# A change to a kernel

A Trainium2 kernel in Tile. Each change is traced through the code before it is run; then its result is given, and at the end why.

## The inputs

From the reference program:

~~~python
D_MODEL = 1024
BATCH = 1
SEQ = 256
DEPTH = 1
CHUNK = 64
Q_BLOCK = 128
HEAD_DIM = 64
D_MIX = D_MODEL
SB_HEADS = 8
SB_WIDTH = SB_HEADS * HEAD_DIM
RW_WIDTH = D_MIX - SB_WIDTH
RW_HEADS = RW_WIDTH // HEAD_DIM
DECAY_LORA = 64
AAA_LORA = 64
GATE_LORA = 128
RW_PROJ = 3 * RW_WIDTH + DECAY_LORA + AAA_LORA + GATE_LORA
PROJ_WIDTH = 3 * SB_WIDTH + RW_PROJ
D_FF = 2816
FFN_HALF = 0.5
RMS_EPS = 1e-6
LNX_EPS = 64e-5
GRID_W = 64
CTX_LEN = 256
EPS = 1e-6
N_HEADS = 8
HEAD_DIM_2 = D_MODEL // 16
QK_W = N_HEADS * 2 * HEAD_DIM_2
V_W = N_HEADS * 2 * HEAD_DIM_2
ATTN_SCALE = HEAD_DIM_2 ** -0.5
ROT_FREQS = HEAD_DIM_2 // 4
ROPE_BASE = 10000.0
LAMBDA_STD = 0.1
F_GROUPS = 4
F_GROUP_DIM = D_MODEL // 8
F_W = F_GROUPS * F_GROUP_DIM
Q_OFF = 0
K_OFF = Q_OFF + QK_W
V_OFF = K_OFF + QK_W
F_OFF = V_OFF + V_W
GA_OFF = F_OFF + F_W
GF_OFF = GA_OFF + D_MODEL
PROJ_W = GF_OFF + D_MODEL
N_GROUPS = 4
EXPERTS_PER_GROUP = 4
N_EXPERTS = N_GROUPS * EXPERTS_PER_GROUP
def setup_inputs(seed=0):
    out = dict(first_inputs(seed))
    for name, value in second_inputs(seed + 1).items():
        if name != "x":
            out[name + "_2"] = value
    return out
def setup_inputs(seed=0):
    import zlib
    import numpy as np
    out = dict(_drawn_inputs(seed))
    spreads = {}
    factors = {'sb_q_norm': 3.624,
     'sb_k_norm': 3.914,
     'rw_w2': 5.597,
     'rw_a0': 3.681,
     'rw_k_k': 4.615,
     'rw_k_a': 3.308,
     'rw_ln_w': 3.91,
     'rw_ln_b': 8.0,
     'norm_ffn2': 3.319,
     'b_mod_2': 3.524,
     'norm1_g_2': 8.0,
     'norm2_g_2': 6.545,
     'lam_q1_2': 64.0,
     'lam_k1_2': 64.0,
     'lam_q2_2': 5.192,
     'lam_k2_2': 4.702,
     'subln_g_2': 8.0,
     'b_router_group_2': 8.0,
     'b_router_expert_2': 8.0,
     'final_g_2': 8.106}
    for name, (base, spread) in spreads.items():
        noise = np.random.default_rng([zlib.crc32(name.encode()), seed]).standard_normal(out[name].shape)
        drawn = base * np.exp(spread * noise) if base else spread * noise
        out[name] = __import__('jax').numpy.asarray(drawn.astype(out[name].dtype))
    for name, factor in factors.items():
        out[name] = (out[name] * factor).astype(out[name].dtype)
    return out
~~~

## The kernel

This version passes the check below. Parts that the changes do not touch are left out, as marked.

~~~python
import itertools
import math
from contextlib import ExitStack
import numpy as np
import concourse.bass as bass
import concourse.tile as tile
from concourse import mybir
F32 = mybir.dt.float32
F32R = mybir.dt.float32r
I32 = mybir.dt.int32
AF = mybir.ActivationFunctionType
OP = mybir.AluOpType
AX = mybir.AxisListType
PSUM = bass.MemoryType.PSUM
T, D, FF = 256, 1024, 2816
EPS = 1e-6
KAP = math.exp(-0.5)
BIG = 1024.0
LAM_INIT = 0.8 - 0.6 * math.exp(0.0)
VEC = {}
_n = 0
for _k, _w in (("n1", 8), ("nm", 8), ("n2", 8), ("g1n", 8), ("g2n", 8), ("sbq", 1), ("sbk", 1),
# ... lines 23 to 26 left out
NV = _n
# ... lines 28 to 74 left out
CFG = dict(
# ... lines 76 to 79 left out
    hp=100, hot={"r": 100, "c": 50, "w": 100, "a": 50},
# ... lines 81 to 85 left out
    raw=4, hi=3, fp=1, f0=(1, 0), mi=13, ri=5, hn=(9, 11),
# ... lines 87 to 89 left out
    moe={"4": 4, "xe": 2, "oh": 2, "h": 3, "1": 2, "m": 16}, raws=(5, 4, 4))
class Stop(Exception):
    pass
def body(tc, I, out, dbg=None, stop=None, R=None):
    nc = tc.nc
    es = ExitStack()
    with es:
        try:
            _body(tc, nc, es, I, out, dbg or {}, stop, dict(CFG, **(R or {})))
        except Stop:
            pass
def _body(tc, nc, es, I, out, dbg, stop, R):
    pool = lambda name, bufs, **k: es.enter_context(tc.tile_pool(name=name, bufs=bufs, **k))
# ... lines 103 to 107 left out
    split = hs.enter_context(tc.tile_pool(name="split", bufs=1, reuse_waits="tile"))
    ph = ExitStack()
    es.enter_context(ph)
    PE, ACT, DVE, POOL = nc.tensor, nc.scalar, nc.vector, nc.gpsimd
    P = {"s": "", "tag": {"a": "s", "b": "s", "p": "r", "g": "r"}, "ps": 0, "n": 0, "n2": 0, "busy": False}
    gens, prio = {}, {}
    def phase(name):
        ph.close()
        P["pool"] = ph.enter_context(tc.tile_pool(name=name, bufs=1, reuse_waits="tile"))
        P["psum"] = ph.enter_context(tc.tile_pool(name="ps" + name, bufs=1, space=PSUM, reuse_waits="tile"))
        P["pairs"] = name == "mid"
        P["b"] = R[name]
        return P["pool"]
    def a4(name, dt=F32):
        return P["att"].tile([128, 1024], dt, name=name, tag="a4", bufs=R["att"]["4"])
    def a2(name, dt=F32):
        return P["att"].tile([128, 512], dt, name=name, tag="a2", bufs=R["att"]["2"])
    def alloc(kind, w, name, dt, tag=None):
        if kind == "2" and P.get("ffn2"):
            return a2(name, dt)
        t = (P["tag"].get(P["s"], P["s"]) if tag is None else tag) + kind
        if t not in P["b"]:
            t = kind
        return P["pool"].tile([128, w], dt, name=name, tag="k" + t, bufs=P["b"][t])
    def t4(name, dt=F32, tag=None):
        return alloc("4", 1024, name, dt, tag)
    def t2(name, dt=F32, tag=None):
        return alloc("2", 512, name, dt, tag)
    def t1(name, dt=F32, tag=None):
        return alloc("1", 256, name, dt, tag)
    def sm(name, w=16):
        assert w <= 32
        return alloc("m", 32, name, F32, None)[:, :w]
    def pa(name):
        t = pp.tile([128, 512], F32, name=name, tag="A", bufs=4)
        return t
    def pc(name, t):
        t = P["psum"].tile([128, 1024], F32, name=name, tag=t, bufs=1)
        return t
    def grab(keep=0):
        while len(P["free"]) <= keep:
            yield True
        return P["free"].pop()
    def pc2(name, t=None):
        if t is None:
            P["n2"] += 1
            t = "CD"[P["n2"] % 2]
        if P["pairs"]:
            t = pc(name, t)
            return [t[:, 0:512], t[:, 512:1024]]
        return [P["psum"].tile([128, 512], F32, name=name, tag=f"{t}{n}", bufs=1) for n in range(2)]
    def start(key, g, off=None):
        gens[key], prio[key] = g, None if off is None else tc.cur_priority + off
    def step(key, n=None):
        s0, p0 = P["s"], tc.cur_priority
        P["s"] = key
        if prio[key] is not None:
            tc.cur_priority = prio[key]
        run(gens[key], n)
        P["s"] = s0
        if prio[key] is not None:
            prio[key] = tc.cur_priority
            tc.cur_priority = p0
    def f32(ap):
        return ap.bitcast(F32)
    def dump(name, ap):
        if name in dbg:
            nc.gpsimd.dma_start(dbg[name], ap)
    def tables(name):
        tc.keep_in_program_order(ACT.preload_act_table_set(name + "_and_others"))
    def mark(name):
        if stop == name:
            raise Stop()
    mm = PE.matmul
    def mm3(o, l, r, first, last):
        mm(o, l[0], r[0], start=first, stop=False)
        mm(o, l[0], r[1], start=False, stop=False)
        mm(o, l[1], r[0], start=False, stop=last)
    nraw = [0]
    def raw_tile():
        return st.tile([128, 2048], F32, name="raw", tag="raw", bufs=R["raw"])
    def load_rows(src, k):
        n, i = R["raws"], nraw[0] % sum(R["raws"])
        if i < n[0]:
            raw = P["raw1"].tile([128, 2048], F32, name="rawa", tag="rawa", bufs=n[0])
        elif i < n[0] + n[1]:
            raw = raw_tile()
        else:
            raw = P["raw2"].tile([128, 2048], F32, name="rawb", tag="rawb", bufs=n[2])
        nraw[0] += 1
        nc.sync.dma_start(raw, src.rearrange("(p k) n -> p (k n)", k=k))
        return raw
    def load(src, nk, n, parts=1):
        raw = raw_tile()
        rv, sv = raw[:, :nk * n].rearrange("p (k n) -> p k n", k=nk), src.rearrange("(k p) n -> p k n", p=128)
        m = nk // parts
        for i in range(parts):
            nc.sync.dma_start(rv[:, m * i:m * i + m], sv[:, m * i:m * i + m])
        return raw
    def split_w(raw, i, sub=None, later=False):
        hi, lo = (split.tile([128, 1024], F32R, name=n, tag=n, bufs=R["hi"]) for n in ("hi", "lo"))
        r = raw[:, 1024 * i:1024 * i + 1024]
        with tc.high_priority(R["hp"] if P["ps"] else 1):
            ACT.activation(hi, r, AF.Copy)
            low = lambda: (sub or DVE).tensor_tensor(lo, r, f32(hi), op=OP.subtract)
            if not later:
                low()
        return hi, lo, low
    def picker(hl_, n):
        per = 1024 // n
        def w(k):
            s_ = slice(n * (k % per), n * (k % per) + n)
            return hl_[k // per][0][:, s_], hl_[k // per][1][:, s_]
        return w
    def chunk(src, nk, n):
        raw = load(src, nk, n)
        return picker([split_w(raw, i) for i in range(nk * n // 1024)], n)
    def cols(w, c0, n, k0=0, nk=8):
        return chunk(w[k0 * 128:(k0 + nk) * 128, c0:c0 + n], nk, n)
    def fm256(w, c0, h, l, nk=8, wk=None, ps=None):
        wk = wk() if wk else cols(w, c0, 256, 0, nk)
        ps = pa("pj") if ps is None else ps
        for f in range(2):
            for k in range(nk):
                wh, wl = wk(k)
                s_ = slice(128 * f, 128 * f + 128)
                mm3(ps[:, 256 * f:256 * f + 256], (wh[:, s_], wl[:, s_]), (h(k), l(k)), k == 0, k == nk - 1)
        return ps
# ... lines 236 to 240 left out
        ps = pa("pj")
# ... lines 242 to 250 left out
    def proj_tm_steps(w, c0, h, l, ps):
        for kh in range(2):
# ... lines 253 to 256 left out
            for k in range(4):
                K = 4 * kh + k
# ... lines 259 to 266 left out
    def wait(name):
        return -max(R["w"][name], 0.01)
    def follow(streams, order):
        late = []
        def advance(k):
            P["s"] = k
            p0, off = tc.cur_priority, R["hot"].get(k, 0)
            tc.cur_priority = p0 - off
            c = next(streams[k], None)
            tc.cur_priority += off
            return c is not True
        def retry():
            for k in dict.fromkeys(late):
                while k in late and advance(k):
                    late.remove(k)
# ... lines 282 to 298 left out
    def proj_tm(w, c0, h, l, ps, pre=None):
        for kh in range(2):
            wk = pre[kh]() if pre else cols(w, c0, 512, 4 * kh, 4)
            for k in range(4):
                K = 4 * kh + k
                wh, wl = wk(k)
                for b in range(2):
                    s = slice(128 * b, 128 * b + 128)
                    mm(ps[b], h(K)[:, s], wh, start=K == 0, stop=False)
                    mm(ps[b], h(K)[:, s], wl, start=False, stop=False)
                    mm(ps[b], l(K)[:, s], wh, start=False, stop=K == 7)
            yield
    def last3(wk, lh, ps, first, last):
        for b in range(len(ps)):
            for n in range(2):
                s_ = slice(512 * n, 512 * n + 512)
                for f in range(2):
                    wh, wl = wk(f)
                    mm3(ps[b][n], lh(f, b), (wh[:, s_], wl[:, s_]), first and f == 0, last and f == 1)
    def down256(w, j, lh, ps, first, last, by_block=False):
# ... lines 319 to 332 left out
    def yield_value(g):
        while True:
            try:
                next(g)
            except StopIteration as e:
                return e.value
    def run(g, n=None):
        k = 0
        while n is None or k < n:
            try:
                next(g)
            except StopIteration:
                return False
            k += 1
        return True
    c1 = cp.tile([128, CST1.shape[1]], F32, name="c1")
    vec = cp.tile([128, NV], F32, name="vec")
    C = lambda k: c1[:, OFF1[k][0]:OFF1[k][0] + OFF1[k][1]]
    V = lambda k, i=0, n=1: vec[:, VEC[k][0] + i:VEC[k][0] + i + n]
    x = []
    nc.sync.dma_start(vec, I["vecs"])
    for b in range(2):
        xb = cp.tile([128, D], F32, name=f"x{b}")
# ... lines 356 to 358 left out
    ones = cp.tile([128, 128], F32, name="ones")
    POOL.memset(ones, 1.0)
    ident = cp.tile([128, 128], F32, name="ident")
    POOL.affine_select(out=ident, in_=ones, pattern=[[1, 128]], compare_op=OP.is_equal, fill=0.0, base=0,
                       channel_multiplier=-1)
    H = [cp.tile([128, 1024], F32R, name=f"H{i}") for i in range(4)]
    K4 = [cp.tile([128, 1024], F32, name=f"K{i}") for i in range(4)]
    nhalf = cp.tile([128, 32], F32, name="nhalf")
    POOL.memset(nhalf, -0.5)
    nones = cp.tile([128, 128], F32, name="nones")
    POOL.memset(nones, -1.0)
    tt = DVE.tensor_tensor
    top, bot = slice(0, 64), slice(64, 128)
    halves = (top, bot)
    def rsqrt(o, ss, scale, eps, n):
        ms = sm("ms", n)
        DVE.tensor_scalar(ms, ss, scale, eps, op0=OP.mult, op1=OP.add)
        POOL.tensor_tensor(o, ms, nhalf[:, :n], op=OP.pow)
    def mean_square(o, xb, scratch):
        ss, ms = sm("ss", 2), sm("ms", 1)
        for n in range(2):
            s_ = slice(512 * n, 512 * n + 512)
            ACT.activation(scratch[:, s_], xb[:, s_], AF.Square, scale=1.0 / 32, accum_out=ss[:, n:n + 1])
        POOL.tensor_scalar(ms, ss[:, 0:1], EPS, ss[:, 1:2], op0=OP.add, op1=OP.add)
        POOL.tensor_tensor(o, ms, nhalf[:, :1], op=OP.pow)
    def normed(xs, name):
        res, rss = [], []
        for b in range(2):
            xn, rs = t4(name), sm("rs", 1)
            mean_square(rs, xs[b], xn)
            res.append(xn)
            rss.append(rs)
        for b in range(2):
            for n in range(2):
                s_ = slice(512 * n, 512 * n + 512)
                DVE.tensor_scalar(res[b][:, s_], xs[b][:, s_], rss[b], None, op0=OP.mult)
        return res
    def hl(name, tag=None):
        if tag == "H":
            h, l = H[0:2], H[2:4]
        else:
            h = [t4(name + "h", F32R, tag) for _ in range(2)]
            l = [t4(name + "l", F32R, tag) for _ in range(2)]
        v = lambda ts: (lambda k: ts[k // 4][:, 256 * (k % 4):256 * (k % 4) + 256])
        return v(h), v(l)
    def tslot(pss, k):
        return pss[(0, 2, 1, 3)[k % 4]][:, 256 * (k // 4):256 * (k // 4) + 256]
    def trans_split(xn, sc, bias, name, tag=None):
# ... lines 407 to 421 left out
        return h, l
    def split2(dh, dl, src):
        ACT.activation(dh, src, AF.Copy)
        tt(dl, src, f32(dh), op=OP.subtract)
    def lead(xs, src, nk, n, sc, bias=None, evac=None, fk=0):
        h, l = hl("", "H")
        xn, rs = [t4("xn") for _ in range(2)], [sm("rs", 1) for _ in range(2)]
        pss, ss = pc2("trp") + pc2("trp"), [sm("ss", 2) for _ in range(2)]
        part = lambda t, n: t[:, 512 * n:512 * n + 512]
        def square(b, n):
            ACT.activation(part(xn[b], n), part(xs[b], n), AF.Square, scale=1.0 / 32, accum_out=ss[b][:, n:n + 1])
        def rstd(b):
            ms = sm("ms", 1)
            POOL.tensor_scalar(ms, ss[b][:, 0:1], EPS, ss[b][:, 1:2], op0=OP.add, op1=OP.add)
            POOL.tensor_tensor(rs[b], ms, nhalf[:, :1], op=OP.pow)
        def scaled(b, n):
            DVE.tensor_scalar(part(xn[b], n), part(xs[b], n), rs[b], None, op0=OP.mult)
        def transposed(b):
            for k in range(8):
                PE.transpose(tslot(pss, k)[:, 128 * b:128 * b + 128], xn[b][:, 128 * k:128 * k + 128], ident)
        with tc.manual_schedule(engines={mybir.EngineType.Activation, mybir.EngineType.DVE, mybir.EngineType.Pool}):
# ... lines 443 to 464 left out
            def low(k):
                if bias is None:
                    DVE.scalar_tensor_tensor(l(k), tslot(pss, k), sc(k), f32(h(k)), op0=OP.mult, op1=OP.subtract)
                else:
                    tt(l(k), ts[k], f32(h(k)), op=OP.subtract)
# ... lines 470 to 486 left out
    def swiglu(xs, g, wg, wu, wd, pre=None):
# ... lines 488 to 495 left out
        acc = [pc2("acc") for _ in range(2)]
        nch = FF // 256
        pend = None
        def down(j, hT, order=False):
            s_ = lambda f, b: slice(256 * f + 128 * b, 256 * f + 128 * b + 128)
            down256(wd, j, lambda f, b: (hT[0][:, s_(f, b)], hT[1][:, s_(f, b)]), acc, j == 0, j == nch - 1, order)
# ... lines 502 to 517 left out
        def add(b, n):
            o = xs[b][:, 512 * n:512 * n + 512]
            DVE.scalar_tensor_tensor(o, acc[b][n], 0.5, o, op0=OP.mult, op1=OP.add)
        M["evac"] = add
        yield
    SC = cp.tile([128, 8, 32], F32, name="SC")
    def silu_c():
        POOL.memset(SC, 0.0)
        for r, nm in ((0, "c"), (1, "cc")):
            ACT.activation(SC[:, :, r], V(nm, 0, 8), AF.Silu)
    modF = cp.tile([128, 3, 4, 4, 2], F32, name="modF")
    sh2p, sc2p, n2p = (cp.tile([128, 8], F32, name=n) for n in ("sh2p", "sc2p", "n2p"))
# ... lines 530 to 534 left out
        tt(t, t, mrow[c], op=OP.add)
# ... lines 536 to 547 left out
    def mod_bcast(hl_, j):
        pg, q = pa("gbp"), slice(32 * j, 32 * j + 1)
        for n in range(2):
            mm(pg, onesr[q], hl_[n][q], start=n == 0, stop=n == 1, tile_position=(32 * j, 0))
        return pg
    w2i = I["w_in_2"]
    col = lambda t: (lambda k: t[:, k:k + 1])
    def modv(name, v, r, norm=None):
        t = cp.tile([128, 8], F32, name=name)
        src = modF[:, v // 2, :, 2 * (v % 2):2 * (v % 2) + 2, r].rearrange("p b j -> p j b")
        tv = t.rearrange("p (j b) -> p j b", j=2)
        if norm is None:
            DVE.tensor_copy(tv, src)
        else:
            DVE.tensor_scalar(tv, src, 1.0, None, op0=OP.add)
            tt(t, t, V(norm, 0, 8), op=OP.mult)
        mods[name] = t
    mod_src = lambda c, k: I["w_mod_2"][128 * k:128 * k + 128, 2048 * c:2048 * c + 2048]
    loaded, todo = {}, [(c, k) for c in range(3) for k in range(8)]
    def mod_load():
        c, k = todo.pop(0)
        loaded[c, k] = [(a4 if "att" in P else t4)("wm") for _ in range(2)]
        for n in range(2):
            nc.sync.dma_start(loaded[c, k][n], mod_src(c, k)[:, 1024 * n:1024 * n + 1024])
    def modulation():
        mrs = [cp.tile([128, 512], F32, name=f"modr{i}") for i in range(2)]
        for c in range(3):
            mr = mrs[c % 2]
            for kh in range(2):
                ps = pa("modp")
                for k in range(4 * kh, 4 * kh + 4):
                    wm = loaded.pop((c, k), None)
                    if wm is None:
                        todo.remove((c, k))
                        raw = st.tile([128, 2048], F32, name="raw", tag="raw", bufs=R["raw"])
# ... lines 583 to 640 left out
    def context_values(n):
        h, l = hl("", "H")
        ps = [pa("vcp") for _ in range(2)]
        yield from proj_tm_steps(w2i, 2048 + 512 * n, h, l, ps)
        for b in range(2):
            ACT.activation(K4[2 + b][:, 512 * n:512 * n + 512], ps[b], AF.Copy)
# ... lines 647 to 651 left out
    for i, _ in enumerate(swiglu(x, gain("n1"), I["ffn1_gate"], I["ffn1_up"], I["ffn1_down"], pre)):
        if i > 1 and i % 2 and len(loaded) < R["m1"]:
            mod_load()
    FIRST = (0, 256)
# ... lines 656 to 667 left out
    omu = cp.tile([128, 14], F32, name="omu")
    DVE.tensor_scalar(omu, V("mu", 0, 14), -1.0, 1.0, op0=OP.mult, op1=OP.add)
    def shift_mix(ps, xo, mu0):
        uom = [(ps[:, 256 * j:256 * j + 256], xo[:, 256 * j:256 * j + 256], mu0 + j) for j in range(2)]
        for u, o, m in uom:
            ACT.activation(o, u, AF.Copy, scale=omu[:, m:m + 1])
        for u, o, m in uom:
            DVE.scalar_tensor_tensor(o[:, 1:], u[:, 0:255], V("mu", m), o[:, 1:], op0=OP.mult, op1=OP.add)
    def done():
        M["h"] = M.get("h", 0) + 1
    def win256(c):
        return psq[c] if c in psq else (yield from fm256_steps(win, c, M["hT"], M["lT"]))
    def proj4(c0, mu0, name, xo=None):
        xo = xo or t4(name)
        for i in range(2):
            ps = yield from win256(c0 + 256 * i)
            shift_mix(ps, xo[:, 512 * i:512 * i + 512], mu0 + 2 * i)
        M[name] = xo
        done()
    def rwkv():
        hT, lT = M["hT"], M["lT"]
# ... lines 689 to 692 left out
        ps = yield from win256(3072)
# ... lines 694 to 731 left out
        DVE.tensor_tensor_scan(cs, E1, sw, 0.0, op0=OP.mult, op1=OP.add)
        tt(sw, cs, sw, op=OP.subtract)
# ... lines 734 to 739 left out
        tt(kk, kk, sq, op=OP.mult)
# ... lines 741 to 746 left out
        tt(kf, kf, xK, op=OP.mult)
        tt(av, kk, av, op=OP.mult)
# ... lines 749 to 759 left out
        LM = [[t4("LM") for _ in range(2)] for _ in range(2)]
# ... lines 761 to 781 left out
        A, TD = t1("A"), t1("TD")
# ... lines 783 to 789 left out
        Q = t2("Q")
# ... lines 791 to 798 left out
        X = t2("X")
# ... lines 800 to 806 left out
        def mm32(ps, l, r):
            for n in range(16):
                for g in range(4):
                    p_ = slice(32 * g, 32 * g + 32)
                    mm(ps[p_, 32 * n:32 * n + 32], l[p_, 32 * n:32 * n + 32], r[p_, 32 * n:32 * n + 32],
                       start=True, stop=True, tile_position=(32 * g, 32 * g))
        ps = pa("zp")
# ... lines 814 to 817 left out
        ps = pa("tp")
# ... lines 819 to 821 left out
        tt(T2, Tm, ps, op=OP.add)
        Tm = T2
        TT = t2("TT")
        DVE.transpose(TT, Tm)
        yield wait("t")
        TF = t4("TF")
        tf = TF.rearrange("p (n t) -> p n t", t=64)
        POOL.memset(TF, 0.0)
        Z = t2("Z")
# ... lines 831 to 854 left out
        XV = []
        for c in range(4):
# ... lines 857 to 863 left out
            X = t1("XV")
# ... lines 865 to 870 left out
        for c in range(4):
            X = XV[c]
# ... lines 873 to 892 left out
            if c < 3:
# ... lines 894 to 900 left out
                if c:
                    SP = t1("SP")
# ... lines 903 to 918 left out
            if c < 3:
                S = Sn
# ... lines 921 to 930 left out
    def side():
# ... lines 932 to 955 left out
        for i in range(2):
            B = t4("BKt")
# ... lines 958 to 1031 left out
        hT, lT = M["hT"], M["lT"]
# ... lines 1033 to 1072 left out
        def causal(t):
            for u in range(2):
                v = t[:, 384 * u:384 * u + 384].rearrange("p (n t) -> p n t", t=128)[:, 0:3:2, :]
                POOL.affine_select(out=v, in_=v, pattern=[[0, 2], [1, 128]], compare_op=OP.is_gt, fill=0.0, base=0,
                                   channel_multiplier=-1)
# ... lines 1078 to 1129 left out
    def rows_tm(w, h, l, ps, js=range(4)):
        for j in js:
            down256(w, j, lambda f, b: (h(2 * j + f)[:, 128 * b:128 * b + 128], l(2 * j + f)[:, 128 * b:128 * b + 128]),
                    ps, j == 0, j == 3, j == 3)
# ... lines 1134 to 1149 left out
        acc = M["acc"] = [None, None]
# ... lines 1151 to 1184 left out
    def mod_steps():
        yield wait("m0")
        for _ in range(R["nm"]):
            if next(gens["m"], True):
                break
            yield 0.95
            yield wait("m")
    with tc.manual_schedule(engines={mybir.EngineType.PE}):
# ... lines 1193 to 1196 left out
    acc = M["acc"]
# ... lines 1198 to 1206 left out
    P["att"] = att.enter_context(tc.tile_pool(name="att", bufs=1, side="right", reuse_waits="tile"))
    P["ffn2"] = True
    for i, _ in enumerate(swiglu(x, lambda k: V("n2", k), I["ffn2_gate"], I["ffn2_up"], I["ffn2_down"])):
# ... lines 1210 to 1226 left out
    DVE.tensor_reduce(l2, lpp, axis=AX.X, op=OP.add)
# ... lines 1228 to 1230 left out
    DVE.tensor_scalar(nl, nl, LAM_INIT, None, op0=OP.subtract)
    ps = pa("nlp")
    mm(ps[:, 0:1], ones[0:1, :], nl, start=True, stop=True)
    nlam = cp.tile([128, 1], F32, name="nlam")
# ... lines 1235 to 1239 left out
    def rope(ps, b, o, scale):
        cosb = C2("cos")[:, 64 * b:64 * b + 64][:, None, :].to_broadcast([128, 8, 64])
        sv = C2("sin")[:, 64 * b:64 * b + 64].rearrange("p (a r f) -> p a r f", a=2, r=2)
        pv = ps.rearrange("p (h a r f) -> p h a r f", h=8, a=2, r=2)
        t = a2("ropet")
        tv = t.rearrange("p (h a r f) -> p h a r f", h=8, a=2, r=2)
        for r in range(2):
            tt(tv[:, :, :, r, :], pv[:, :, :, 1 - r, :], sv[:, :, r, :][:, None].to_broadcast([128, 8, 2, 16]), op=OP.mult)
        tt(o.rearrange("p (h d) -> p h d", h=8), ps.rearrange("p (h d) -> p h d", h=8), cosb, op=OP.mult)
        tt(o, o, t, op=OP.add)
    QT, KlT, Vl = [], [], []
    def qk_proj(c0, dst, scale, w0=None):
        pend = None
        def tr(ro):
            q = a4("qk2T")
            for jj in range(2):
                pt = pa("qkt")
                for j in range(2):
                    for b in range(2):
                        PE.transpose(pt[:, 256 * j + 128 * b:256 * j + 128 * b + 128],
                                     ro[b][:, 256 * jj + 128 * j:256 * jj + 128 * j + 128], ident)
                ACT.activation(q[:, 512 * jj:512 * jj + 512], pt, AF.Copy, scale=scale)
            dst.append(q)
        for n in range(2):
# ... lines 1264 to 1266 left out
            for b in range(2):
                o = a2("ro")
                rope(ps[b], b, o, scale)
                ro.append(o)
            if pend:
                tr(pend)
# ... lines 1273 to 1275 left out
    def v_proj():
        Vl.extend([a4("Vl") for _ in range(2)])
        for n in range(2):
            ps = pc2("vlp")
            yield from proj_tm(w2i, 2048 + 512 * n, hT, lT, ps)
            for b in range(2):
                ACT.activation(Vl[b][:, 512 * n:512 * n + 512], ps[b], AF.Copy)
# ... lines 1283 to 1292 left out
    tl = lambda t, h: t[h // 4][:, 256 * (h % 4):256 * (h % 4) + 256]
    vsrc = lambda kb, h: (Vc[kb] if kb < 2 else Vl[kb - 2])[:, 128 * h:128 * h + 128]
    side_n = [0]
    def side_bank():
        side_n[0] += 1
        return P["psum"].tile([128, 512], F32, name="pj", tag=f"D{side_n[0] % 2}", bufs=1)
# ... lines 1299 to 1301 left out
    def attention():
        pav = {}
        def front(h, qb):
            p, ss = [], sm("sse", 2)
            sc = [pa("scp") for _ in range(2)]
            for n, kT in enumerate((KcT, KlT)):
                for ps, half in zip(sc, halves):
                    mm(ps[:, 256 * n:256 * n + 256], tl(QT, h)[half, 128 * qb:128 * qb + 128], tl(kT, h)[half],
                       start=True, stop=True)
            for i, ps in enumerate(sc):
                mx = sm("mx", 1)
                DVE.tensor_reduce(mx, ps, axis=AX.X, op=OP.max, negate=True)
                e = a2("pe")
                ACT.activation(e, ps, AF.Exp, bias=mx, accum_out=ss[:, i:i + 1])
                p.append(e)
            rc, cf = sm("rc", 2), sm("cf", 1)
            DVE.reciprocal(rc, ss)
# ... lines 1319 to 1321 left out
        def back(h, qb, a, rc):
            if h % 4 == 0:
                if qb == 0:
                    pav["t"] = pc2("pav", "C")
                pav[qb] = pav["t"][qb]
            pt = pa("aT")
            for kb in range(4):
                PE.transpose(pt[:, 128 * kb:128 * kb + 128], a[:, 128 * kb:128 * kb + 128], ident)
            aT = a2("aT")
            ACT.activation(aT, pt, AF.Copy)
# ... lines 1332 to 1337 left out
        def norm(n):
            for b in range(2):
                rs = sm("rs8", 4)
                rsqrt(rs, ss8[b][:, 4 * n:4 * n + 4], 1.0 / 128, EPS, 4)
                hv = heads[b][:, 512 * n:512 * n + 512].rearrange("p (h d) -> p h d", h=4)
                tt(hv, hv, rs[:, :, None].to_broadcast([128, 4, 128]), op=OP.mult)
        def turn(n):
            ps = [side_bank() for _ in range(2)]
            for b in range(2):
                for k in range(4):
                    o = 256 * (k // 2) + 128 * b
                    PE.transpose(ps[k % 2][:, o:o + 128], heads[b][:, 512 * n + 128 * k:512 * n + 128 * k + 128], ident)
            h_, l_ = t4("aTh", F32R), t4("aTl", F32R)
            for k in range(4):
                src, o = ps[k % 2][:, 256 * (k // 2):256 * (k // 2) + 256], slice(256 * k, 256 * k + 256)
                ACT.activation(h_[:, o], src, AF.Copy, scale=sub)
                DVE.scalar_tensor_tensor(l_[:, o], src, sub, f32(h_[:, o]), op0=OP.mult, op1=OP.subtract)
            aT_.append((h_, l_))
        prev = None
        for h in range(8):
# ... lines 1358 to 1378 left out
    def fourier():
        fT = t4("fT")
        for i in range(2):
            ACT.activation(fT[:, 512 * i:512 * i + 512], fm256(w2i, 3072 + 256 * i, hT, lT, ps=side_bank()), AF.Copy)
            yield
        AB = [t4("AB") for _ in range(2)]
        for b in range(2):
            for gg in range(2):
                ps = pa("fft")
                for g in range(2):
                    G = 2 * gg + g
# ... lines 1390 to 1393 left out
        for gg in range(2):
            ps = pa("fft2")
            for g in range(2):
                G = 2 * gg + g
# ... lines 1398 to 1406 left out
        for i in range(4):
            sg = t2("sg")
            ACT.activation(sg, fm256(w2i, 4608 + 256 * i, hT, lT, ps=side_bank()), AF.Tanh, scale=0.5)
            yield
            pF = fm256(I["w_four_out_2"], 256 * i, fo[0], fo[1], 4, ps=side_bank())
# ... lines 1412 to 1416 left out
    def gate_a(i):
        ACT.activation(sga[i // 2][:, 512 * (i % 2):512 * (i % 2) + 512],
                       fm256(w2i, 3584 + 256 * i, hT, lT, ps=side_bank()), AF.Tanh, scale=0.5)
    sc2, sh2 = mods["sc2"], mods["sh2"]
    wr, rbias = cp.tile([128, 8, 20], F32, name="wr"), cp.tile([128, 20], F32, name="rbias")
    ltr = cp.tile([128, 256], F32R, name="ltr")
    def router():
        nc.sync.dma_start(wr[:, :, 0:4], I["w_router_group_2"].rearrange("(k p) n -> p k n", p=128))
        nc.sync.dma_start(wr[:, :, 4:20], I["w_router_expert_2"].rearrange("(k p) n -> p k n", p=128))
        nc.sync.dma_start(rbias, rows("rb"))
        nc.sync.dma_start(n2p.rearrange("p (h j) -> p h j", h=2),
                          bass.AP(tensor=I["n2row"].tensor, offset=I["n2row"].offset, ap=[[4, 128], [512, 2], [1, 4]]))
        DVE.tensor_copy(ltr[:, 0:128], C("lt"))
# ... lines 1430 to 1432 left out
        tt(shw, wr, b8(sh2), op=OP.mult)
        DVE.tensor_reduce(shs, shw.rearrange("p k n -> p n k"), axis=AX.X, op=OP.add)
        tt(wr, wr, b8(sc2), op=OP.mult)
        ps = pa("rbp")
# ... lines 1437 to 1451 left out
    P["raw1"] = es.enter_context(tc.tile_pool(name="raw1", bufs=1, side="right", reuse_waits="tile"))
    g1b, g2b = K4[1], K4[3]
    part = lambda t, n: t[:, 512 * n:512 * n + 512]
    for n in range(2):
        ACT.activation(part(g1b, n), mod_bcast(mhl[0], n), AF.Copy)
        ACT.activation(part(g2b, n), mod_bcast(mhl[1], 2 + n), AF.Copy)
    aTh, aTl = (lambda k, n=n: aT_[k // 4][n][:, 256 * (k % 4):256 * (k % 4) + 256] for n in range(2))
    yh, yl = hl("y2", "H")
    for i in range(4):
        pA = fm256(I["w_attn_out_2"], 256 * i, aTh, aTl)
# ... lines 1462 to 1465 left out
        for f in range(2):
            k, yf = 2 * i + f, ya[:, 256 * f:256 * f + 256]
            ACT.activation(yh(k), yf, AF.Copy, scale=0.5)
            DVE.scalar_tensor_tensor(yl(k), yf, 0.5, f32(yh(k)), op0=OP.mult, op1=OP.subtract)
    acc = [pc2("acc") for _ in range(2)]
    rows_tm(I["w_out_2"], yh, yl, acc)
    L, rsx = cp.tile([128, 2, 20], F32, name="L"), cp.tile([128, 2], F32, name="rsx")
    xnh, xnl, xT = H[0:2], H[2:4], [t4("xT") for _ in range(2)]
    pl = pa("lgp")
    route = tc.manual_schedule(engines={mybir.EngineType.DVE, mybir.EngineType.Activation})
    route.__enter__()
    def x_add(b):
        ss, ms = sm("ss", 2), sm("ms", 1)
        for n in range(2):
            t, o = t2("mixt"), part(x[b], n)
            tt(t, acc[b][n], part(g1b, n), op=OP.mult)
            tt(o, o, t, op=OP.add)
            ACT.activation(t, o, AF.Square, scale=1.0 / 32, accum_out=ss[:, n:n + 1])
        POOL.tensor_scalar(ms, ss[:, 0:1], EPS, ss[:, 1:2], op0=OP.add, op1=OP.add)
        POOL.tensor_tensor(rsx[:, b:b + 1], ms, nhalf[:, :1], op=OP.pow)
        dump(f"x4_{b}", x[b])
    def x_turn(b):
        for kh in range(2):
            ps = pa("trp")
            for k in range(4):
                o = 512 * kh + 128 * k
                PE.transpose(ps[:, 128 * k:128 * k + 128], x[b][:, o:o + 128], ident)
            if b:
                DVE.tensor_copy(part(xT[b], kh), ps)
            else:
                ACT.activation(part(xT[b], kh), ps, AF.Copy)
    rows4 = lambda t: t.rearrange("p (h q j) -> p h j q", h=2, j=4)
    tiles4 = lambda t: t.rearrange("p (h j q) -> p h j q", h=2, j=4)
    def x_high(b):
        for h in range(2):
            ACT.activation(tiles4(xnh[b])[:, h], rows4(x[b])[:, h], AF.Copy, scale=rsx[:, b:b + 1])
    def x_low(b):
        for h in range(2):
            DVE.scalar_tensor_tensor(tiles4(xnl[b])[:, h], rows4(x[b])[:, h], rsx[:, b:b + 1], tiles4(f32(xnh[b]))[:, h],
                                     op0=OP.mult, op1=OP.subtract)
    def logits(b):
        for k in range(8):
            mm(pl[:, 32 * b:32 * b + 20], xT[b][:, 128 * k:128 * k + 128], wr[:, k, :], start=k == 0, stop=k == 7)
    rk, sel = cp.tile([128, 2, 5, 4], F32, name="rk"), cp.tile([128, 2, 4], F32, name="sel")
    m16 = cp.tile([128, 2, 16], F32R, name="m16")
# ... lines 1511 to 1517 left out
        tt(gt, vj, vi, op=OP.is_gt)
        tt(eq, vj, vi, op=OP.is_equal)
        tt(eq, eq, tri, op=OP.mult)
        tt(gt, gt, eq, op=OP.add)
# ... lines 1522 to 1538 left out
    P["raw2"] = hs.enter_context(tc.tile_pool(name="raw2", bufs=1, reuse_waits="tile"))
    mp = phase("moe")
    def s3(name, n=4):
        return sm(name, 2 * n).rearrange("p (b n) -> p b n", b=2)
# ... lines 1543 to 1545 left out
    big = lambda name, dt=F32: mp.tile([128, 2, 16], dt, name=name, tag=name, bufs=1)
# ... lines 1547 to 1549 left out
    mm(pr[:, 16:32], ltr[:, 0:128], m16[:, 1, :], start=False, stop=True)
    oh = [alloc("oh", 1024, "oh", F32R, "") for _ in range(2)]
    def one_hot(b, e0, n):
        tt(oh[b].rearrange("p (e s) -> p e s", e=16)[:, e0:e0 + n],
           C("iota")[:, None, 0:64].to_broadcast([128, n, 64]),
           pr[:, 16 * b + e0:16 * b + e0 + n, None].to_broadcast([128, n, 64]), op=OP.is_equal)
# ... lines 1556 to 1560 left out
    def fold(v, name, op, r=None):
        a, r = sm(name + "a", 4), sm(name + "f", 2) if r is None else r
        av = a.rearrange("p (b n) -> p b n", b=2)
        pt_(av, v[:, :, 0:2], v[:, :, 2:4], op=op)
        pt_(r[:, :, None], av[:, :, 0:1], av[:, :, 1:2], op=op)
        return r
    def chosen(v, name):
        a, r = big(name + "a"), s3(name)
        a = by4(a)
        pt_(a, v, g4(sel), op=OP.mult)
        pt_(a[:, :, 0:2], a[:, :, 0:2], a[:, :, 2:4], op=OP.add)
        pt_(r, a[:, :, 0], a[:, :, 1], op=OP.add)
        return r
    gl = L[:, :, 0:4]
    leg, rke = chosen(by4(L[:, :, 4:20]), "leg"), chosen(rk[:, :, 1:5], "rke")
    e1_, e2_ = s3("e1"), s3("e2")
    for i, e in enumerate((e1_, e2_)):
        POOL.tensor_scalar(e, rke, float(i), None, op0=OP.is_equal)
    ed, tg, td = sm("ed", 10), s3("tg"), s3("td")
# ... lines 1580 to 1597 left out
    ghl = mp.tile([128, 2, 2, 4], F32R, name="ghl", tag="ghl", bufs=1)
    POOL.tensor_copy(ghl[:, :, 0], gates)
    pt_(ghl[:, :, 1], gates, f32(ghl[:, :, 0]), op=OP.subtract)
    gov, ov, ovs = big("gov"), big("ov"), sm("ovs", 2)
    POOL.tensor_scalar(ov, pr16, 64.0 - BIG, None, op0=OP.is_ge)
    pt_(ov, ov, f32(m16), op=OP.mult)
    pt_(by4(gov), by4(ov), e4(gates), op=OP.mult)
    fg = K4[2]
    nc.gpsimd.dma_start(fg, bass.AP(tensor=I["final_g_2"].tensor, offset=I["final_g_2"].offset, ap=[[0, 128], [1, D]]))
    gsl = sm("gsl", 8)
    novi = mp.tile([1, 1], I32, name="novi", tag="novi", bufs=1)
    xe, hps, yaccs, hTs, backs = {}, {}, {}, {}, {}
    experts = (I["w_exp_gate_2"], I["w_exp_up_2"], I["w_exp_down_2"])
    def gather(p):
        t = alloc("xe", 2048, "xe", F32, "")
        for u in range(2):
            xe[p + u] = lambda k, u=u: t[:, 256 * k + 128 * u:256 * k + 128 * u + 128]
        for k in range(8):
            if k % 2 == 0:
                ps = pa("gat")
            o, s_ = ps[:, 256 * (k % 2):256 * (k % 2) + 256], slice(128 * k, 128 * k + 128)
            for i, w in enumerate((xnh, xnl)):
                for b in range(2):
                    mm(o, w[b][:, s_], oh[b][:, 128 * p:128 * p + 256], start=i + b == 0, stop=i + b == 2)
            DVE.tensor_scalar(t[:, 256 * k:256 * k + 256], o, sc2p[:, k:k + 1], sh2p[:, k:k + 1], op0=OP.mult, op1=OP.add)
            if p == 0 and k in (1, 3):
                one_hot(k // 2, 4, 12)
    def places():
        ps = pa("gsl")
# ... lines 1627 to 1630 left out
        v = ps[:, 0:32].rearrange("p (q h i) -> p q h i", h=2, i=2)
        for u, s_ in enumerate(halves):
            DVE.tensor_copy(gsl[s_], v[s_, :, 0, u])
            tt(gsl[s_], gsl[s_], v[s_, :, 1, u], op=OP.add)
        DVE.tensor_reduce(ovs, ov, axis=AX.X, op=OP.add)
        po = pa("ovp")
        for b in range(2):
            mm(po[0:1, 0:1], ovs[:, b:b + 1], ones[:, 0:1], start=b == 0, stop=b == 1)
        DVE.tensor_copy(novi, po[0:1, 0:1])
    def back(p):
        t = backs[p] = t1("back", F32R)
        ps = pa("oht")
        for b in range(2):
            PE.transpose(ps[:, 128 * b:128 * b + 128], f32(oh[b][:, 128 * p:128 * p + 128]), ident)
        DVE.tensor_copy(t, ps[:, 0:256])
    def pair_mm(o, l, r, first, last):
        for u in range(2):
            mm(o[halves[u]], l[:, 64 * u:64 * u + 64], r[u], start=first, stop=last, tile_position=(0, 64 * u))
    def product(p, w, ps):
        for h in range(2):
            raw = [load_rows(w[2 * p + u][512 * h:512 * h + 512], 4) for u in range(2)]
            for j in range(4):
                k = 4 * h + j
                pair_mm(ps, xe[p](k), [r[:, 512 * j:512 * j + 512] for r in raw], k == 0, k == 7)
    def gate(p):
        ps = pa("pg")
        product(p, experts[0], ps)
        hps[p] = alloc("h", 512, "hp", F32, "")
        ACT.activation(hps[p], ps, AF.Silu)
    def up(p):
        ps = pa("pu")
        product(p, experts[1], ps)
        DVE.scalar_tensor_tensor(hps[p], ps, gsl[:, p:p + 1], hps[p], op0=OP.mult, op1=OP.mult)
    def hidden_T(hp, t):
        ps = pa("eT")
        for f in range(4):
            o = 256 * (f // 2) + f % 2
            PE.transpose(ps[:, 128 * f:128 * f + 128], hp[:, o:256 * (f // 2) + 256:2], ident)
        ACT.activation(t, ps, AF.Copy)
        return t
    def down(p):
        yaccs[p] = pc2("yacc")
        raws = []
        for j in range(2):
            raws.append([load_rows(experts[2][2 * p + u][256 * j:256 * j + 256], 2) for u in range(2)])
        steps = [(f, n) for f in range(4) for n in range(2)]
        if p == 7:
            steps.sort(key=lambda v: v[1])
        for f, n in steps:
            o = 1024 * (f % 2) + 512 * n
            pair_mm(yaccs[p][n], hTs[p][:, 128 * f:128 * f + 128], [r[:, o:o + 512] for r in raws[f // 2]], f == 0, f == 3)
    def scatter(p):
        yf, yh_, yl_ = t4("yf"), t4("yh", F32R), t4("yl", F32R)
        for n in range(2):
            tt(part(yf, n), yaccs[p][n], part(g2b, n), op=OP.mult)
            ACT.activation(part(yh_, n), part(yf, n), AF.Copy)
            tt(part(yl_, n), part(yf, n), f32(part(yh_, n)), op=OP.subtract)
        def add():
            for n in range(2):
                for b in range(2):
                    r, ps = backs[p][:, 128 * b:128 * b + 128], pa("scat")
                    mm(ps, r, part(yh_, n), start=True, stop=False)
                    mm(ps, r, part(yl_, n), start=False, stop=True)
                    tt(part(x[b], n), part(x[b], n), ps, op=OP.add)
        return add
    def overflow():
        nov = nc.values_load(novi, min_val=0, max_val=512)
        with tc.If(nov > 0):
            xo = []
            for b in range(2):
                t, xT = t4("yf"), t4("yh")
                tt(t, f32(xnh[b]), f32(xnl[b]), op=OP.add)
                for k in range(8):
                    ps = pa("gat")
                    PE.transpose(ps[:, 0:128], t[:, 128 * k:128 * k + 128], ident)
                    DVE.tensor_scalar(xT[:, 128 * k:128 * k + 128], ps[:, 0:128], sc2p[:, k:k + 1], sh2p[:, k:k + 1],
                                      op0=OP.mult, op1=OP.add)
                xo.append(xT)
            acc = [pc2("yacc") for _ in range(2)]
            for e in range(16):
                hp, hT = t4("hp"), t4("hT")
                hp, hT = ([part(t, b) for b in range(2)] for t in (hp, hT))
                for w in range(2):
                    ps = [pa("pg") for _ in range(2)]
                    for h in range(2):
                        raw = load_rows(experts[w][e][512 * h:512 * h + 512], 4)
                        for j in range(4):
                            k = 4 * h + j
                            for b in range(2):
                                mm(ps[b], xo[b][:, 128 * k:128 * k + 128], raw[:, 512 * j:512 * j + 512], start=k == 0,
                                   stop=k == 7)
                    for b in range(2):
                        if w:
                            DVE.scalar_tensor_tensor(hp[b], ps[b], gov[:, b, e:e + 1], hp[b], op0=OP.mult, op1=OP.mult)
                        else:
                            ACT.activation(hp[b], ps[b], AF.Silu)
                for b in range(2):
                    hidden_T(hp[b], hT[b])
                for j in range(2):
                    raw = load_rows(experts[2][e][256 * j:256 * j + 256], 2)
                    for i in range(2):
                        f = 2 * j + i
                        for b in range(2):
                            for n in range(2):
                                o = 1024 * i + 512 * n
                                mm(acc[b][n], hT[b][:, 128 * f:128 * f + 128], raw[:, o:o + 512], start=e == 0 and f == 0,
                                   stop=e == 15 and f == 3)
            for b in range(2):
                t = t4("yf")
                for n in range(2):
                    tt(part(t, n), acc[b][n], part(g2b, n), op=OP.mult)
                    tt(part(x[b], n), part(x[b], n), part(t, n), op=OP.add)
    gather(0)
    route.__exit__(None, None, None)
    with tc.manual_schedule(engines={mybir.EngineType.PE}):
        add = None
        for p in range(8):
            gate(p)
            if p:
                down(p - 1)
                add = scatter(p - 1)
            else:
                places()
            up(p)
            if p % 2 and p < 7:
                gather(p + 1)
            back(p)
            if add:
                add()
            hTs[p] = hidden_T(hps[p], alloc("h", 512, "hT", F32, ""))
            if p == 6:
                overflow()
        down(7)
        scatter(7)()
    xn, sq = [t4("xn") for _ in range(2)], t4("sq")
    rs, ss = [sm("rs", 1) for _ in range(2)], [sm("ss", 2) for _ in range(2)]
    for n in range(2):
        for b in range(2):
            ACT.activation(part(sq, n), part(x[b], n), AF.Square, scale=1.0 / 32, accum_out=ss[b][:, n:n + 1])
            if not (b and n):
                tt(part(xn[b], n), part(x[b], n), part(fg, n), op=OP.mult)
    for b in range(2):
        ms = sm("ms", 1)
        POOL.tensor_scalar(ms, ss[b][:, 0:1], EPS, ss[b][:, 1:2], op0=OP.add, op1=OP.add)
        POOL.tensor_tensor(rs[b], ms, nhalf[:, :1], op=OP.pow)
    for b in range(2):
        for n in range(2):
            o = part(xn[b], n)
            if b and n:
                DVE.scalar_tensor_tensor(o, part(x[b], n), rs[b], part(fg, n), op0=OP.mult, op1=OP.mult)
            elif n:
                DVE.tensor_scalar(o, o, rs[b], None, op0=OP.mult)
            else:
                ACT.activation(o, o, AF.Copy, scale=rs[b])
            (nc.sync if n else nc.scalar).dma_start(out[0, 128 * b:128 * b + 128, 512 * n:512 * n + 512], o)
def arrays_of(inputs):
    a = {k: np.ascontiguousarray(np.asarray(v)) for k, v in inputs.items()}
    f = lambda v: v.reshape(-1, 128).T
    src = dict(n1=a["norm_ffn1"], nm=a["norm_mix"], n2=a["norm_ffn2"], g1n=a["norm1_g_2"], g2n=a["norm2_g_2"],
               sbq=np.concatenate([a["sb_q_norm"][0]] * 2), sbk=np.concatenate([a["sb_k_norm"][0]] * 2),
               sbo=a["sb_out_norm"], mu=a["rw_mu"], w0=a["rw_w0"], a0=a["rw_a0"], kk=a["rw_k_k"],
               ka=a["rw_k_a"], rk=a["rw_r_k"], c=a["c_2"], cc=a["c_ctx_2"], subln=a["subln_g_2"])
    src["bm"] = a["b_mod_2"].reshape(3, 4, 4, 128).transpose(0, 2, 1, 3)
    d = {"vecs": np.ascontiguousarray(np.concatenate([f(src[k].reshape(-1)) for k in VEC], 1)),
         "cst1": CST1, "cst2": CST2}
    d["lams"] = np.ascontiguousarray(np.concatenate([a[k].reshape(1, 64) for k in
# ... lines 1797 to 1809 left out
def kernel(**inputs):
# ... lines 1811 to 1815 left out
    for name, a in arrays_of(inputs).items():
        arrays[f"in_{name}_dram"] = a
        args[name] = nc.dram_tensor(f"in_{name}_dram", a.shape, mybir.dt.from_np(a.dtype), kind="ExternalInput").ap()
    out = nc.dram_tensor("out_0_dram", (1, T, D), F32, kind="ExternalOutput").ap()
    with _tile.TileContext(nc) as tc:
        body(tc, args, out)
    r = _run(nc, [arrays], core_ids=[0])
    return r.results[0]["out_0_dram"]
~~~

## The check

Each version is built for the chip and then run in the instruction-level simulator with its race detector on. The run must end, and the outputs must be finite and agree with the reference within bounds. A version can fail by a data race, a semaphore race, a deadlock, NaN or inf, wrong values, a read of memory that it has not written, or a refusal by the build. The simulator fills memory that was never written with NaN and refuses most reads of bytes that still belong to an earlier tile. Tile gives a tile its slot at its first write; tiles of one tag take their slots in the order in which the code first writes them, while other ready work may be reordered; a deadlock over slots is found when the kernel is built.

## Change 1, to the kernel above

~~~diff
--- before.py
+++ after.py
@@ -1646,20 +1646,23 @@
     def pair_mm(o, l, r, first, last):
         for u in range(2):
             mm(o[halves[u]], l[:, 64 * u:64 * u + 64], r[u], start=first, stop=last, tile_position=(0, 64 * u))
-    def product(p, w, ps):
-        for h in range(2):
-            raw = [load_rows(w[2 * p + u][512 * h:512 * h + 512], 4) for u in range(2)]
+    ahead = {}
+    def fetch(p, i):
+        return [[load_rows(experts[i][2 * p + u][512 * h:512 * h + 512], 4) for u in range(2)] for h in range(2)]
+    def product(p, i, ps):
+        raws = ahead.pop((p, i), None) or fetch(p, i)
+        for h, raw in enumerate(raws):
             for j in range(4):
                 k = 4 * h + j
                 pair_mm(ps, xe[p](k), [r[:, 512 * j:512 * j + 512] for r in raw], k == 0, k == 7)
     def gate(p):
         ps = pa("pg")
-        product(p, experts[0], ps)
+        product(p, 0, ps)
         hps[p] = alloc("h", 512, "hp", F32, "")
         ACT.activation(hps[p], ps, AF.Silu)
     def up(p):
         ps = pa("pu")
-        product(p, experts[1], ps)
+        product(p, 1, ps)
         DVE.scalar_tensor_tensor(hps[p], ps, gsl[:, p:p + 1], hps[p], op0=OP.mult, op1=OP.mult)
     def hidden_T(hp, t):
         ps = pa("eT")
@@ -1694,6 +1697,10 @@
                     tt(part(x[b], n), part(x[b], n), ps, op=OP.add)
         return add
     def overflow():
+        def load_few(src, k):
+            raw = alloc("xe", 2048, "xo", F32, "")
+            nc.sync.dma_start(raw, src.rearrange("(p k) n -> p (k n)", k=k))
+            return raw
         nov = nc.values_load(novi, min_val=0, max_val=512)
         with tc.If(nov > 0):
             xo = []
@@ -1713,7 +1720,7 @@
                 for w in range(2):
                     ps = [pa("pg") for _ in range(2)]
                     for h in range(2):
-                        raw = load_rows(experts[w][e][512 * h:512 * h + 512], 4)
+                        raw = load_few(experts[w][e][512 * h:512 * h + 512], 4)
                         for j in range(4):
                             k = 4 * h + j
                             for b in range(2):
@@ -1727,7 +1734,7 @@
                 for b in range(2):
                     hidden_T(hp[b], hT[b])
                 for j in range(2):
-                    raw = load_rows(experts[2][e][256 * j:256 * j + 256], 2)
+                    raw = load_few(experts[2][e][256 * j:256 * j + 256], 2)
                     for i in range(2):
                         f = 2 * j + i
                         for b in range(2):
@@ -1759,6 +1766,7 @@
                 add()
             hTs[p] = hidden_T(hps[p], alloc("h", 512, "hT", F32, ""))
             if p == 6:
+                ahead.update({(7, i): fetch(7, i) for i in range(2)})
                 overflow()
         down(7)
         scatter(7)()
~~~

### Trace

1. Hunks in order.
- Hunk 1: `product` takes an index `i`; new `ahead` and `fetch`; all four `load_rows` of a product now precede its matmuls. Touches tags `rawa` (5 slots), `raw` (4), `rawb` (4), counter `nraw`.
- Same hunk: `gate` passes 0, `up` passes 1; PSUM tag `A` unchanged.
- Hunk 2: `load_few` allocates [128, 2048] F32 by `alloc("xe", 2048, "xo", F32, "")`, loaded on the sync queue.
- Hunks 3 and 4: inside `tc.If(nov > 0)` gate, up and down weights come from `load_few`.
- Hunk 5: at `p == 6`, eight loads for pair 7 are issued before `overflow()` and read after it.

2. Same data in `product`? `fetch(p, i)` returns `[h][u]` of `experts[i][2p+u][512h:512h+512]` with k=4, the old expression, since `w` was `experts[0]` or `experts[1]`. For p=7: experts 14 and 15, rows 0:512 and 512:1024. `ahead.pop((7, 0))` returns a non-empty list, so nothing is loaded twice. `ahead` is filled at p=6 and popped at p=7, so both keys exist when used.

3. The raw ring in the loop. `raws=(5, 4, 4)`, `i = nraw % 13`: 0-4 `rawa`, 5-8 `raw`, 9-12 `rawb`. The printed callers of `load_rows` are now `fetch` (for `product` and the prefetch) and `down`; callers in left-out lines are not visible, so load numbers start from 0 here.
- p=0: gate 0-3, up 4-7.
- p=1: gate 8-11, down(0) 12-15, up 16-19.
- p≥1 starts at 8+12(p-1): p=3 gate 32-35, down(2) 36-39, up 40-43.
- p=6: gate 68-71, down(5) 72-75, up 76-79.
Each pass of 13 gives every tag exactly its `bufs` tiles, so load L needs the slot of load L-13 at any starting offset. Does hoisting h=1 create a cycle? The sync queue order is unchanged: h=0 u=0,1, then h=1 u=0,1. Load L-13 is read by matmuls one iteration earlier in PE program order, so four live tiles per product fit.

4. The prefetch across the `If`. Loads 80-87: indices 2, 3, 4 (`rawa`), 5-8 (`raw`), 9 (`rawb`). They wait on loads 67-74: up(5)'s last tile, gate(6), three tiles of down(5). All their readers come before `overflow()`. The eight tiles stay live through the `If`, where no `load_rows` remains, so nothing inside asks for those tags. Afterwards down(6) takes 88-91, waiting on 75-78 (down(5), up(6)), already read. down(7) takes 92-95, waiting on 79-82: up(6) and gate(7), both earlier on PE. At down(6), up(7)'s four tiles plus down(6)'s four are live, and gate(7)'s four at most still draining: 12 of 13.

5. Which slots does `load_few` use? `alloc` forms `t = "" + "xe"`, found in `moe={... "xe": 2 ...}`, giving `tag="kxe", bufs=2`. `gather` allocates the same way, `alloc("xe", 2048, "xe", F32, "")`, same shape and dtype. No space is added, and the two slots are shared.

6. Who holds `kxe` at the `If`? `gather(0)` runs before the loop; `if p % 2 and p < 7: gather(p + 1)` gives gather(2), (4), (6) at p=1, 3, 5. `xe[p + u]` points both pairs at one tile.
- gather(0) tile: read by p=0, 1. gather(2): p=2, 3.
- gather(4): last read in `up(5)`, free before the `If`.
- gather(6): read by p=6 and by `xe[7](k)` in gate(7) and up(7), after the `If`. It holds one slot throughout.
One slot is left for 16 × (2×2 + 2) = 96 `load_few` tiles.

7. Can 96 tiles run through one slot? Follow e=0.
- Tile 0 (w=0, h=0): DMA, then eight `mm(ps[b], xo[b][...], raw[:, 512*j:...])`, j=0-3, b=0-1. These need `xo`, two `A` banks and this tile only.
- Tile 1 (h=1): allocated after tile 0's last reader in program order; its DMA waits for that release. k=4-7, `stop` at k=7.
- Tiles 2, 3: w=1, likewise.
- Tiles 4, 5: down, j=0, 1, reading `hT[b]` made by `hidden_T` from w=0, 1, with no need of a later raw tile.
- Tile 95 (e=15, j=1): f=2, 3, `stop` at f=3, released before the block ends.
No instruction reads two `load_few` tiles, so one slot serialises load and matmul without a cycle. The question is whether the slot is fixed by rotation, which would put tile 1 on the gather(6) slot and deadlock, since gate(7) follows the block. Tile gives a slot at the first write, from the free slots of the tag; the order rule concerns order of first writes within a tag. gather(6) was first written before all 96, and nothing in `kxe` is allocated after the block. Each tile takes the slot its predecessor released. The effect of `reuse_waits="tile"` on slot choice is not printed, and the Trainium skill does not say; this remains the open risk.

8. Release inside the block, readers outside. When `nov` is 0 the 96 loads are skipped; the gather(6) tile and the eight prefetched tiles are written outside the block and read outside it, so the skip removes no writer. When the block runs, it writes only the other `kxe` slot. The first write, tile 0, follows `up(5)`'s reads of gather(4) through the tile release that Tile tracks.

9. Other tags inside the block. `k4` has 4 slots: `xo[0]`, `xo[1]`, `hp`, `hT`, untouched by the diff. `acc` takes `pc2("yacc")` twice; `yaccs[5]` was consumed in `scatter(5)` and down(6) comes after. Hunk 5 allocates no PSUM.

10. Legality of `load_few`. Gate source [512, 512] with k=4 gives 128 × 2048; down source [256, 1024] with k=2 gives 128 × 2048. Each fills the whole tile, F32 to F32 with no cast, identical to the `dma_start` in `load_rows`. Matmul slices are at most `o = 1024 + 512`, ending at 2048, all written bytes.

11. Neighbours on the sync queue. The eight prefetches sit after up(6)'s loads and before the block. The Trainium skill, DMA: Bandwidth & Descriptors, warns that completion is not in issue order, so gate(7) cannot lean on queue position; its matmuls depend on each raw tile's own write, which Tile guards. The prefetch waits resolve on PE work preceding the block (step 4), so the queue reaches the block.

12. Weighing. Values are unchanged (steps 2, 10), the raw ring has room (steps 3, 4), and no fault is certain. The riskiest new access is the second `load_few` write while gather(6) holds a `kxe` slot; a build-time slot deadlock is possible only under fixed rotation. It is closed by `raw = load_few(...)` standing inside the `h` and `j` loops, one live tile at a time, with gather(4) freed by `up(5)`. The forecast is a pass, with deadlock as the next candidate.

Verdict before the run: it passes the check (chance of passing: 66 in 100).

### Result

The version deadlocked.

~~~text
DeadlockException: Deadlock detected!
Tile xo_10055 (needed by I-9992, BassTileConditionalBlock from kernel.py::1705) is waiting for a slot of tag 'kxe' of pool 'moe' (bufs=2); only 1 of that tag's slots is held (by xe_9773), but this control-flow block can't start until as many are free as its body uses.
Tile rawa_11477 (needed by I-11478, InstDMACopy from kernel.py::198) is waiting for a slot of tag 'rawa' (without tag= or offset=, a tile's tag is its name) of pool 'raw1' (bufs=5); all of that tag's slots are held by rawa_11400, rawa_11475, rawa_9962, rawa_9964, rawa_9966.
If the tiles on a line above must be live at the same time, raise bufs= for their tag or give some of them another tag.
  line 1828, in kernel: with _tile.TileContext(nc) as tc:
~~~

## Trying a fix

The first line says that the `tc.If(nov > 0)` block needs a free `kxe` slot for `xo_10055`, and that the block starts only when as many of its slots are free as its body uses. Only `xe_9773` is held, so the body counts both of `bufs=2`. That tile is gather(6)'s, read by gate(7) and up(7) after the block: a cycle, set off by `alloc("xe", 2048, "xo", F32, "")`. The second line follows: load 93 (`rawa_11477`) waits behind loads 91, 92 and prefetches 80 to 82, whose readers stand behind the block. The body needs a tag with nothing live across it. The prefetch takes 8 of 13 ring tiles, so started at index 0 it takes five `rawa` and three `raw`, leaving all four `rawb` slots to `load_few` without new space.

~~~diff
--- before.py
+++ after.py
@@ -1699,5 +1699,5 @@
     def overflow():
         def load_few(src, k):
-            raw = alloc("xe", 2048, "xo", F32, "")
+            raw = P["raw2"].tile([128, 2048], F32, name="rawb", tag="rawb", bufs=R["raws"][2])
             nc.sync.dma_start(raw, src.rearrange("(p k) n -> p (k n)", k=k))
             return raw
@@ -1767,4 +1767,5 @@
             hTs[p] = hidden_T(hps[p], alloc("h", 512, "hT", F32, ""))
             if p == 6:
+                nraw[0] += -nraw[0] % sum(R["raws"])
                 ahead.update({(7, i): fetch(7, i) for i in range(2)})
                 overflow()
~~~

Before the block, `rawb` holds loads 74 to 77, read by down(5) and up(6), so all four slots come free. The counter moves from 80 to 91, and the prefetch never touches `rawb`. Afterwards down(6) takes one `raw` and three `rawb`; down(7) takes one `rawb` and three `rawa` freed by gate(7). First-write order keeps the later `rawb` tiles behind the block's. No space is added. The remaining risk is DMA tiles live across the conditional block, which looks modest. Chance of passing: 86 in 100.

The patched version passed the check.

The run confirms that a body whose weight loads are confined to `rawb` builds and passes; the patched version was not run on a chip. The patch cures the fault for the check and keeps the eight-tile prefetch. It gives up slots for the body's weight loads, four instead of the 13 they had before the change, and skips ring positions. The load numbers count from 0, a guess at left-out lines; rounding `nraw` does not rest on it.

## Why change 1 failed

The deciding rule comes from the message: a control-flow block "can't start until as many are free as its body uses". The block needs its slots together, at its start; freeing each tile before the next does not lower that need here. Before the change the body allocated nothing in `kxe`, so the `gather(6)` tile could cross it, and no ring tile crossed the block.

On a chip. The build stops while the instructions are being ordered, so no program exists and nothing reaches a chip.

The trace in hindsight. Steps 5 and 6 found the shared tag and the slot held by `gather(6)`. Step 7 went wrong: "one slot serialises load and matmul without a cycle" and "Each tile takes the slot its predecessor released." It applied the straight-line rule, a slot at first write, inside `tc.If`, and tested only fixed rotation. It never asked what the block, scheduled as one unit, must have free on entry.

The printed code gave the warning: the change made `kxe` a tag that the body allocates from while `xe[7](k)` is still to be read afterwards. The patched version moves the body's loads to `rawb` and keeps the prefetch off that tag.

Step 12's "possible only under fixed rotation" is false, and "one live tile at a time" closes nothing. Step 8's "When the block runs, it writes only the other `kxe` slot" rests on the same assumption. Step 12's "no fault is certain" falls with them. Step 3's "one iteration earlier" is off for the first gate load of an iteration, whose load L-13 is the last tile of `up(p - 2)`; this has no bearing on the fault.

To carry over. When a change makes the body of a `tc.If` allocate from a tag, list the tiles of that tag that are written before the block and read after it. If the body allocates more tiles than the slots left free, the block can wait for a held slot and the build can deadlock, as it did here, even when each of the body's tiles is last read before the code writes the next.
